# A change to a kernel

A Trainium2 kernel in raw Bass. Each change is traced through the code before it is run; then its result is given, and at the end why.

## The inputs

From the reference program:

~~~python
D_MODEL = 1024
BATCH = 1
SEQ = 256
DEPTH = 1
N_HEADS = 16
HEAD_DIM = 64
ATTN_W = N_HEADS * HEAD_DIM
Q_BLOCK = 128
LRU_W = D_MODEL
N_LRU_BLOCKS = 16
LRU_BLOCK = LRU_W // N_LRU_BLOCKS
CONV_W = 4
LRU_C = 8.0
N_BRANCHES = 2
IN_COLS = 3 * ATTN_W + N_HEADS + 2 * LRU_W + N_BRANCHES * D_MODEL
SPLITS = (ATTN_W, 2 * ATTN_W, 3 * ATTN_W, 3 * ATTN_W + N_HEADS,
          3 * ATTN_W + N_HEADS + LRU_W, 3 * ATTN_W + N_HEADS + 2 * LRU_W)
N_EXPERTS = 32
TOP_K = 4
D_EXPERT = D_MODEL
SWIGLU_ALPHA = 1.702
SWIGLU_LIMIT = 7.0
EXPERT_BLOCK = 256
RMS_EPS = 1e-6
kernel_name = "hybrid_fox_rglru_moe_block"
_drawn_inputs = setup_inputs
def setup_inputs(seed: int = 0) -> dict:
    key = jax.random.key(seed)
    ks = jax.random.split(key, 24)
    L, D, E, I = DEPTH, D_MODEL, N_EXPERTS, D_EXPERT
    nrm = lambda k, shape, s: jax.random.normal(k, shape, jnp.float32) * s
    u = jax.random.uniform(ks[9], (L, LRU_W), jnp.float32, 0.9, 0.999)
    p = u ** (1.0 / LRU_C)
    return {
        "x": nrm(ks[0], (BATCH, SEQ, D), 1.0),
        "norm1_scale": 1.0 + nrm(ks[1], (L, D), 0.02),
        "w_in": nrm(ks[2], (L, D, IN_COLS), D ** -0.5),
        "f_bias": 2.0 + nrm(ks[3], (L, N_HEADS), 0.5),
        "gate_bias": nrm(ks[4], (L, N_BRANCHES * D), 0.02),
        "conv_w": nrm(ks[5], (L, CONV_W, LRU_W), CONV_W ** -0.5),
        "conv_b": nrm(ks[6], (L, LRU_W), 0.02),
        "rg_wa": nrm(ks[7], (L, N_LRU_BLOCKS, LRU_BLOCK, LRU_BLOCK), LRU_BLOCK ** -0.5),
        "rg_ba": nrm(ks[8], (L, N_LRU_BLOCKS, LRU_BLOCK), 0.02),
        "rg_wx": nrm(ks[10], (L, N_LRU_BLOCKS, LRU_BLOCK, LRU_BLOCK), LRU_BLOCK ** -0.5),
        "rg_bx": nrm(ks[11], (L, N_LRU_BLOCKS, LRU_BLOCK), 0.02),
        "rg_lambda": jnp.log(p / (1.0 - p)),
        "w_attn_proj": nrm(ks[12], (L, ATTN_W, D), ATTN_W ** -0.5),
        "w_rec_proj": nrm(ks[13], (L, LRU_W, D), LRU_W ** -0.5),
        "w_out": nrm(ks[14], (L, D, D), D ** -0.5),
        "norm2_scale": 1.0 + nrm(ks[15], (L, D), 0.02),
        "router_w": nrm(ks[16], (L, D, E), D ** -0.5),
        "router_b": nrm(ks[17], (L, E), 0.01),
        "moe_w1": nrm(ks[18], (L, E, D, 2 * I), D ** -0.5),
        "moe_b1": nrm(ks[19], (L, E, 2 * I), 0.02),
        "moe_w2": nrm(ks[20], (L, E, I, D), I ** -0.5),
        "moe_b2": nrm(ks[21], (L, E, D), 0.02),
        "final_norm_scale": 1.0 + nrm(ks[22], (D,), 0.02),
    }
def setup_inputs(seed=0):
    import zlib
    import numpy as np
    out = dict(_drawn_inputs(seed))
    spreads = {}
    factors = {'gate_bias': 10.237,
     'rg_ba': 15.421,
     'rg_bx': 10.443,
     'moe_b1': 5.281,
     'moe_b2': 6.088,
     'final_norm_scale': 22.706}
    for name, (base, spread) in spreads.items():
        noise = np.random.default_rng([zlib.crc32(name.encode()), seed]).standard_normal(out[name].shape)
        drawn = base * np.exp(spread * noise) if base else spread * noise
        out[name] = __import__('jax').numpy.asarray(drawn.astype(out[name].dtype))
    for name, factor in factors.items():
        out[name] = (out[name] * factor).astype(out[name].dtype)
    return out
~~~

## The kernel

This version passes the check below. Parts that the changes do not touch are left out, as marked.

~~~python
import concourse.bass as bass
from concourse import mybir
from contextlib import ExitStack
fp32 = mybir.dt.float32
fp32r = mybir.dt.float32r
i32 = mybir.dt.int32
u32 = mybir.dt.uint32
ALU = mybir.AluOpType
ACT = mybir.ActivationFunctionType
AXX = mybir.AxisListType.X
P = 128
T = 256
TT = T // P
D = 1024
DC = D // P
HEADS = 16
DH = 64
PAIRS = HEADS // 2
CONV = 4
E = 32
TOPK = 4
EP = E // 2
CAP = 64
MAX_ROUNDS = T // CAP
HID = 2 * D
EPS = 1e-6
ALPHA = 1.702
LIMIT = 7.0
LRU_C = 8.0
NEG = -1.0e30
NOT_HERE = -1000.0
GELU_A = 0.044715
GELU_C = 0.7978845608028654
NB = 512
R = 6
SLOT = 4096
RAW = 3
HI = 3
LOW_X = 5
SLOTS = 8
# ... lines 41 to 45 left out
CH_X, CH_Q, CH_K, CH_V, CH_Y, CH_G, CH_AP, CH_RP, CH_O = 0, 2, 4, 6, 8, 10, 14, 16, 18
MIX_CHUNKS = 20
Y_STEPS, G_STEPS = (0, 1, 4, 5), (2, 3, 6, 7, 8, 9, 10, 11)
STEPS = len(Y_STEPS) + len(G_STEPS)
W1_CHUNKS = DC
W2_CHUNKS = DC // 2
PAIR_CHUNKS = W1_CHUNKS + W2_CHUNKS
TWO = 2 * PAIR_CHUNKS
assert TWO % SLOTS == 0
SLOT_OF = [(5, 7, 2, 6, 0, 3, 1, 4)[n % SLOTS] for n in range(TWO)]
U_XNT, U_X, U_Q, U_K, U_V, U_Y, U_G, U_AP, U_RP, U_O, U_XNT2 = 0, 4, 8, 12, 16, 20, 24, 32, 36, 40, 44
MIX_USES = 48
# ... lines 58 to 60 left out
def build(nc, x, norm1_scale, w_in, f_bias, gate_bias, conv_w, conv_b, rg_wa, rg_ba, rg_wx, rg_bx,
# ... lines 62 to 64 left out
    with ctx:
        def sb(name, shape, dt=fp32):
            return ctx.enter_context(nc.sbuf_tensor(name, shape, dt))
        def sem(name):
            return ctx.enter_context(nc.semaphore(name))
        def place(name, before_, shape):
            with ExitStack() as held:
                if before_:
                    held.enter_context(nc.sbuf_tensor(name + "_before", [P, before_], fp32))
                return held.enter_context(nc.sbuf_tensor(name, shape, fp32r))
# ... lines 75 to 78 left out
        ROW = 2048
# ... lines 80 to 87 left out
        def row(n):
            return arena[:, n, :]
        def by_token(ap):
            return ap.rearrange("p (t d) -> p t d", t=TT)
        def by_chan(ap):
            return ap.rearrange("p (c t) -> p c t", c=DC)
        xs = by_token(row(0))
# ... lines 95 to 98 left out
        squares = by_token(row(3))
# ... lines 100 to 122 left out
        lin = row(5)[:, 0:1024]
        gated = row(5)[:, 1024:2048]
        r6 = row(6)
        sel = r6[:, 0:256].rearrange("p (t s) -> p t s", t=TT)
        selG = r6[:, 256:512].rearrange("p (t s) -> p t s", t=TT)
        selGT = r6[:, 512:768].rearrange("p (t s) -> p t s", t=TT)
        oneh = r6[:, 768:1024].rearrange("p (t k e) -> p t k e", t=TT, k=TOPK)
        onehG = r6[:, 1024:1280].rearrange("p (t k e) -> p t k e", t=TT, k=TOPK)
        lg = r6[:, 1280:1344].rearrange("p (t e) -> p t e", t=TT)
        mask = r6[:, 1344:1408].rearrange("p (t e) -> p t e", t=TT)
        gateE = r6[:, 1408:1472].rearrange("p (t e) -> p t e", t=TT)
        posm = r6[:, 1472:1544].rearrange("p (t e) -> p t e", t=TT)
        top8 = r6[:, 1544:1560].rearrange("p (t k) -> p t k", t=TT)
        idx8 = r6[:, 1560:1576].rearrange("p (t k) -> p t k", t=TT).bitcast(u32)
        idxf = r6[:, 1576:1592].rearrange("p (t k) -> p t k", t=TT)
        gk = r6[:, 1592:1600].rearrange("p (t k) -> p t k", t=TT)
        rout = r6[:, 1600:1632]
        n2b = row(11)[:, 0:D]
        fnb = row(11)[:, 0:D]
        b1s = row(11)[0:8, D:D + NB]
        b2s = row(11)[32:36, D:D + NB]
        rw = row(11)[:, D + NB:D + NB + DC * E].rearrange("p (k e) -> p k e", k=DC)
        rb = row(11)[:, D + NB + DC * E:D + NB + DC * E + E]
        ident = sb("ident", [P, P])
        causal = sb("causal", [P, 3, P])
        before = sb("before", [P, P])
        ones = sb("ones", [P, P])
        slot_no = sb("slot_no", [P, CAP])
        expert_no = sb("expert_no", [P, E])
        pvT = sb("pvT", [P, PV_ROWS])
        pvH = sb("pvH", [P, PV_ROWS])
        sp = sb("sp", [P, 3, DC])
        fb = sb("fb", [HEADS, 1])
        negc_parts = ctx.enter_context(nc.sbuf_tensor("negc_parts", [P, T + P], fp32r))
        head_rows = ctx.enter_context(nc.sbuf_tensor("head_rows", [P, HEADS], fp32r))
        stat = sb("stat", [P, 3 * TT])
        sumsq = sb("sumsq", [P, TT, 2])
        eps = sb("eps", [P, 1])
        probs = sb("probs", [P, 2, 2, 3 * P])
        ftmp = probs[0:HEADS, :, :, :].rearrange("p a b c -> p (a b c)")
        negc = ftmp[:, 2 * T:2 * T + T + P]
        mx = sb("mx", [P, 2, 4])
        den = sb("den", [P, 2, 4])
        pT = sb("pT", [P, 2, 3 * P])
        rounds_i = sb("rounds_i", [P, 1], i32)
        bank = [ctx.enter_context(nc.psum_tensor(f"bank{i}", [P, NB], fp32)) for i in range(8)]
        H, G, Y = bank[0:4], bank[4:6], bank[6:8]
# ... lines 170 to 196 left out
        attn_ready, summed, merged_ready = sem("attn_ready"), sem("summed"), sem("merged_ready")
        ms_ready, xn_ready, pvT_ready, sp_ready = sem("ms_ready"), sem("xn_ready"), sem("pvT_ready"), sem("sp_ready")
        negc_ready, xc_ready, lru_m, h_ready = sem("negc_ready"), sem("xc_ready"), sem("lru_m"), sem("h_ready")
        scores_read, negmx_ready, probs_ready = sem("scores_read"), sem("negmx_ready"), sem("probs_ready")
        gelu_lin, rec_ready = sem("gelu_lin"), sem("rec_ready")
        mask_ready, rounds_ready = sem("mask_ready"), sem("rounds_ready")
        scatter_empty = sem("scatter_empty")
        top_neg = sem("top_neg")
        sel_ready, selG_ready, posm_ready = sem("sel_ready"), sem("selG_ready"), sem("posm_ready")
        glu_ready, lin_ready, slots_eq, act_ready = sem("glu_ready"), sem("lin_ready"), sem("slots_eq"), sem("act_ready")
        y1_out, inv_ready, summed_up = sem("y1_out"), sem("inv_ready"), sem("summed_up")
        g_free = [sem("g0_free"), sem("g1_free")]
        def use(n):
            return n % 4, n // 4
        def wait_mix_chunk_used(eng, n):
            b, before_ = use(U_O + 2 + n - CH_O if n >= CH_O else U_X + 2 * n + 1)
            eng.wait_ge(full[b], before_ + 1)
        def wait_mix_half_used(eng, n, h):
            if CH_V <= n < CH_V + 2:
                wait_mix_chunk_used(eng, n)
            else:
                b, before_ = use(U_X + 2 * n + h)
                eng.wait_ge(full[b], before_ + 1)
        def chunk(n):
            return ring[:, n % RAW, :].rearrange("p (k n) -> p k n", k=DC)
        def w_high(n):
            return high_w[:, n % 2, :].rearrange("p (k n) -> p k n", k=DC)
        def w_low(n):
            return low_w[:, n % RAW, :].rearrange("p (k n) -> p k n", k=DC)
        def expert_slot(odd, j):
            n = SLOT_OF[odd * PAIR_CHUNKS + j]
            return ring[:, n, :] if n < R else \
                arena[:, 2 * n - 5:2 * n - 3, :].rearrange("p a b -> p (a b)")
        def load_biases(eng, table, dst, first, done):
            eng.dma_start(dst, table[0, first, :].rearrange("e (b n) -> (e b) n", n=NB)).then_inc(done, 16)
        def half_cols(u):
            return slice(u % 2 * 2 * P, (u % 2 + 1) * 2 * P)
        HALF_CHUNKS = 2 * MIX_CHUNKS
        VECTOR_HALVES = [u for u in range(HALF_CHUNKS) if (u % 2 == 0) != (u // 2 == MIX_CHUNKS - 1)]
        def split_low(eng, engine, u, done):
            eng.wait_ge(high, u + 1)
            n, c = u // 2, half_cols(u)
            engine.tensor_tensor(w_low(n)[:, :, c], chunk(n)[:, :, c], w_high(n)[:, :, c], ALU.subtract) \
                  .then_inc(done, 1)
        def further_rounds(eng, body):
            eng.wait_ge(rounds_ready, 1)
            n = eng.value_load(rounds_i[0:1, 0:1], min_val=1, max_val=MAX_ROUNDS)
            with eng.If(n > 1):
                with eng.Fori(1, n) as r:
                    body(r)
        block = ctx.enter_context(nc.Block())
        @block.sync
        def _(sp_):
            for s in (glu_ready, lin_ready, act_ready, gated_ready, y0_out, y1_out):
                sp_.sem_inc(s, 1)
            for t in range(TT):
                sp_.dma_start(xs[:, t, :], x[0][t * P:(t + 1) * P, :]).then_inc(x_in[t], 16)
            def rows(first, count, src):
                sp_.dma_start(pv[first:first + count, :], src).then_inc(pv_in, 16)
# ... lines 256 to 264 left out
            def mix_chunk(n, src):
                if n >= RAW:
                    wait_mix_chunk_used(sp_, n - RAW)
                if n == 0:
                    for half, done in ((0, first_in), (1, slot_full[0])):
                        cols = slice(half * 2 * P, (half + 1) * 2 * P)
                        sp_.dma_start(chunk(0)[:, :, cols], src[:, cols].rearrange("(k p) n -> p k n", p=P)) \
                           .then_inc(done, 16)
                    return
                sp_.dma_start(chunk(n), src.rearrange("(k p) n -> p k n", p=P)) \
                   .then_inc(slot_full[n % RAW], 16)
# ... lines 276 to 290 left out
            def load(j, i, odd):
                s, dst = SLOT_OF[odd * PAIR_CHUNKS + j], expert_slot(odd, j)
                if j < W1_CHUNKS:
                    sp_.dma_start(dst.rearrange("p (e n) -> p e n", e=2),
                                  moe_w1[0, bass.ds(i * 2, 2), j * P:(j + 1) * P, :]
                                  .rearrange("e p n -> p e n")).then_inc(slot_full[s], 16)
                    return
                k = 2 * (j - W1_CHUNKS)
                for e in range(2):
                    sp_.dma_start(dst[:, e * 2048:(e + 1) * 2048].rearrange("p (k n) -> p k n", k=2),
                                  moe_w2[0, bass.ds(i * 2 + e, 1), k * P:(k + 2) * P, :]
                                  .rearrange("e (k p) n -> p (e k) n", p=P)).then_inc(slot_full[s], 16)
            def wait_used(g, j):
                if j < W1_CHUNKS - 1:
                    sp_.wait_ge(w1_used, g * (W1_CHUNKS - 1) + (j + 1))
                elif j == W1_CHUNKS - 1:
                    sp_.wait_ge(hidden_full, g * 4 + 4)
                elif j < PAIR_CHUNKS - 1:
                    sp_.wait_ge(w2_used, g * (W2_CHUNKS - 1) + (j - W1_CHUNKS + 1))
                else:
                    sp_.wait_ge(y_full, g * 2 + 2)
            def wait_slot(g, j):
                if j >= SLOTS:
                    wait_used(g, j - SLOTS)
                else:
                    wait_used(g - 1, j + PAIR_CHUNKS - SLOTS)
            def pair_number(r, ii, odd):
                i = ii * 2 + odd
                g = i + r * EP
                return (g if isinstance(g, int) else sp_.snap(g)), i
            def load_rest(r, ii, odd, next_i=None):
                g, i = pair_number(r, ii, odd)
                sp_.wait_ge(b1_used, g + 1)
                load_biases(sp_, moe_b1, b1s, bass.ds(i * 2 + 2, 2) if next_i is None else slice(0, 2), b1_full)
                for j in range(SLOTS, PAIR_CHUNKS):
                    wait_slot(g, j)
                    load(j, i, odd)
            def load_first(r, ii, odd):
                g, i = pair_number(r, ii, odd)
                for j in range(SLOTS):
                    wait_slot(g + 1, j)
                    load(j, i + 1, 1 - odd)
                    if j + PAIR_CHUNKS - SLOTS == W1_CHUNKS:
                        load_biases(sp_, moe_b2, b2s, bass.ds(i * 2 + 2, 2), b2_full)
# ... lines 335 to 365 left out
        def _(pool):
            step = [0]
            def link(ins):
                step[0] += 1
                ins.then_inc(pool_step, 1)
                pool.wait_ge(pool_step, step[0])
            pl = nc.gpsimd
            link(pl.memset(ident[:], 0.0))
# ... lines 374 to 379 left out
            pl.memset(xp[:, :, 0:CONV - 1], 0.0).then_inc(xp_zero, 1)
            pl.memset(ones[:], 1.0).then_inc(consts_ready, 1)
            link(pl.memset(causal[:], 0.0))
            for j in (0, 2):
# ... lines 384 to 393 left out
            def low(u):
                if u not in VECTOR_HALVES and u < HALF_CHUNKS:
                    split_low(pool, pl, u, low_by_pool)
            def gelu_arg_out(n):
                c = slice(2 * n, 2 * n + 2)
                b, before_ = use(U_Y + Y_STEPS[n])
                pool.wait_ge(free[b], before_ + 1)
                pool.wait_ge(h_ready, DC)
                pl.tensor_tensor(gtmp[:, c, :], yT[:, c, :], yT[:, c, :], ALU.mult).then_inc(gelu_sq, 1)
                pool.wait_ge(gelu_lin, n + 1)
                pl.tensor_tensor(gtmp[:, c, :], gtmp[:, c, :], yT[:, c, :], ALU.mult).then_inc(gelu_arg, 1)
            for u in range(2 * CH_Y + 4):
                low(u)
            for s in range(STEPS):
                if s in Y_STEPS:
                    gelu_arg_out(Y_STEPS.index(s))
                if s - 2 in Y_STEPS:
                    n = Y_STEPS.index(s - 2)
                    c = slice(2 * n, 2 * n + 2)
                    pool.wait_ge(recH_ready, n + 1)
                    pl.tensor_tensor(recL[:, c, :], hT[:, c, :], recH[:, c, :], ALU.subtract).then_inc(recL_ready, 1)
                low(2 * CH_Y + 4 + s)
            for u in range(2 * CH_AP + 4, HALF_CHUNKS):
                low(u)
            def gate_round(r):
                with pool.Fori(0, EP) as i:
                    g = pool.snap(i + r * EP)
                    for j in range(2):
                        c = slice(j * NB, (j + 1) * NB)
                        pool.wait_ge(sig_ready, g * 2 + (j + 1))
                        pool.wait_ge(act_ready, g * 2 + 1)
                        pl.tensor_tensor(gated[:, c], glu[:, c], sig[:, c], ALU.mult) \
                          .then_inc(gated_ready, 1)
            gate_round(0)
            further_rounds(pool, gate_round)
            pool.wait_ge(final_in, 16)
            pool.wait_ge(summed_up, 1)
            for h in range(2):
                cols = slice(h * NB, (h + 1) * NB)
                pl.tensor_tensor(xn2[:, 0, cols], xs[:, 0, cols], fnb[:, cols], ALU.mult).then_inc(scaled, 1)
        @block.tensor
        def _(pe):
            mm, tr = nc.tensor.matmul, nc.tensor.transpose
            def split(u):
                pe.wait_ge(low_by_vector if u in VECTOR_HALVES else low_by_pool, u // 2 + 1)
            def mm3(out_, stationary, moving, start, stop):
                mm(out_, stationary[0], moving[0], start=start, stop=False)
                mm(out_, stationary[0], moving[1], start=False, stop=False)
                return mm(out_, stationary[1], moving[0], start=False, stop=stop)
            xn_parts = (xnH, xnL)
            pe.wait_ge(ident_ready, 1)
            pe.wait_ge(pv_in, 16 * 7)
            tr(bank[5][:, 0:PV_ROWS], pv[:, :], ident[0:PV_ROWS, 0:PV_ROWS]).then_inc(pv_full, 1)
            def transposed(n0, src):
                for n in range(4):
                    b, before_ = use(n0 + n)
                    if before_:
                        pe.wait_ge(free[b], before_)
                    for c in range(2):
                        for t in range(TT):
                            last = tr(bank[b][:, (c * TT + t) * P:(c * TT + t + 1) * P],
                                      src[:, t, (2 * n + c) * P:(2 * n + c + 1) * P], ident[:])
                    last.then_inc(full[b], 1)
# ... lines 457 to 480 left out
            def token_rows(b, src, t, ch, ready=None):
                for k in range(DC):
                    if ready is not None and k % 2 == 0:
                        pe.wait_ge(ready, k // 2 + 1)
                    last = mm3(b[:, :], (src[0][:, k, t * P:(t + 1) * P], src[1][:, k, t * P:(t + 1) * P]),
                               (w_high(ch)[:, k, :], w_low(ch)[:, k, :]), start=(k == 0), stop=(k == DC - 1))
                return last
            def gates(c):
                pe.wait_ge(xc_ready, c + 1)
                if c >= 2:
                    pe.wait_ge(gates_read, c - 1)
                for g in range(2):
                    last = mm(bank[6 + c % 2][:, g * T:(g + 1) * T], wbd[:, g, c, :], xc[:, c, :],
                              start=True, stop=True)
                last.then_inc(gates_full, 1)
# ... lines 496 to 533 left out
            def probs_transposed(p, a):
                pe.wait_ge(probs_ready, 2 * p + a + 1)
                if p or a:
                    pe.wait_ge(pt_read, 2 * p + a)
                for j in range(3):
                    last = tr(bank[6][:, j * P:(j + 1) * P], probs[:, p % 2, a, j * P:(j + 1) * P], ident[:])
                last.then_inc(pt_full, 1)
            def values(p, a):
                h = 2 * p + a
                rows = slice(DH * a, DH * (a + 1))
                pe.wait_ge(pt_read, 2 * p + a + 1)
                if p and a == 0:
                    pe.wait_ge(attn_ready, p)
                mm(bank[7][rows, 0:T], vS[:, 0, h * DH:(h + 1) * DH], pT[:, a, 0:T], start=True, stop=False)
                last = mm(bank[7][rows, P:T], vS[:, 1, h * DH:(h + 1) * DH], pT[:, a, T:3 * P],
                          start=False, stop=True)
                if a == 1:
                    last.then_inc(o_full, 1)
# ... lines 552 to 575 left out
            def transposed2(t):
                for h in range(2):
                    b, before_ = use(U_XNT2 + 2 * t + h)
                    pe.wait_ge(free[b], before_)
                    pe.wait_ge(xn_ready, TT + 2 * t + h + 1)
                    for c in range(4):
                        last = tr(bank[b][:, c * P:(c + 1) * P], xn2[:, t, (4 * h + c) * P:(4 * h + c + 1) * P],
                                  ident[:])
                    last.then_inc(full[b], 1)
            def logits(t):
                for k in range(DC):
                    if k % 4 == 0:
                        b, before_ = use(U_XNT2 + 2 * t + k // 4)
                        pe.wait_ge(free[b], before_ + 1)
                    last = mm(bank[4 + 2 * t][:, 0:E], xn2T[:, k, t * P:(t + 1) * P], rw[:, k, :],
                              start=(k == 0), stop=(k == DC - 1))
                last.then_inc(logits_full, 1)
# ... lines 593 to 602 left out
            def row_on_slots(out_, rows, n):
                p0 = 32 if rows is b2s else 0
                k = 4 if rows is b2s else 8
                return mm(out_, ident[p0:p0 + k, p0 + n:p0 + n + 1].to_broadcast([k, CAP]), rows[:, :],
                          start=True, stop=False)
            def first_biases(banks):
                for b in banks:
                    for e in range(2):
                        last = row_on_slots(H[b][e * CAP:(e + 1) * CAP, :], b1s, e * 4 + b)
                return last
# ... lines 613 to 619 left out
            pe.wait_ge(consts_ready, 6)
            pe.wait_ge(mask_ready, 1)
            mm(bank[7][:, 0:E], before[:], mask[:, 0, :], start=True, stop=True)
            mm(bank[7][:, E:2 * E], ones[:], mask[:, 0, :], start=True, stop=False)
            pe.wait_ge(mask_ready, 2)
            mm(bank[7][:, E:2 * E], before[:], mask[:, 1, :], start=False, stop=True)
            mm(bank[7][:, 2 * E:3 * E], ones[:], mask[:, 0, :], start=True, stop=False)
            mm(bank[7][:, 2 * E:3 * E], ones[:], mask[:, 1, :], start=False, stop=True).then_inc(pos_full, 1)
            def gather(number):
                pe.wait_ge(sel_ready, number)
                for j in range(2):
                    for c in range(4):
                        for t in range(TT):
                            last = mm(G[j][:, c * P:(c + 1) * P],
                                      xn2[:, t, (4 * j + c) * P:(4 * j + c + 1) * P], sel[:, t, :],
                                      start=(t == 0), stop=(t == TT - 1))
                    last.then_inc(g_full[j], 1)
            def scatter(uses, y_out, last=False):
                for n in range(4):
                    t, half = n // 2, n % 2
                    if t == 0:
                        pe.wait_ge((y0_out, y1_out)[half], y_out)
                    if t == 0 or not last:
                        pe.wait_ge(g_free[half], uses[half] + t)
                    mm((Y if last and t else G)[half][:, :], selGT[:, t, :], yS[:, half * NB:(half + 1) * NB],
                       start=True, stop=True).then_inc(g_full[half], 1)
            def expert_round(r):
                u0, u1 = r * G0_ROUND, r * G1_ROUND
                if not isinstance(r, int):
                    pe.wait_ge(g_free[0], u0)
                    pe.wait_ge(g_free[1], u1)
                if isinstance(r, int):
                    first_biases((2,))
# ... lines 653 to 655 left out
                def pair(i, odd):
                    g = pe.snap(i + r * EP)
                    a0 = u0 + 1 + i * G0_PAIR
                    a1 = u1 + 1 + i * G1_PAIR
                    pe.wait_ge(g_free[0], a0)
                    for k in range(W1_CHUNKS):
                        s_ = SLOT_OF[odd * PAIR_CHUNKS + k]
# ... lines 663 to 676 left out
                        if k == 2:
                            pe.wait_ge(selG_ready, g + 1)
                            pe.wait_ge(g_free[0], a0 + 2)
                            for t in range(TT):
                                last = tr(G[0][:, t * P:(t + 1) * P], selG[:, t, :], ident[:])
# ... lines 682 to 687 left out
                        if k == 4:
                            pe.wait_ge(g_free[0], a0 + 3)
                            pe.wait_ge(g_free[1], a1 + 2)
                            gather(r * (EP + 1) + (i + 2))
                    for j in range(2):
                        pe.wait_ge(act_ready, g * 2 + (j + 2))
                        if j == 0:
                            pe.wait_ge(g_free[1], a1 + 3)
                        else:
                            pe.wait_ge(g_free[0], a0 + 4)
                        for c in range(4):
                            last = tr(G[1 - j][:, c * P:(c + 1) * P],
                                      actS[:, (4 * j + c) * P:(4 * j + c + 1) * P], ident[:])
                        last.then_inc(g_full[1 - j], 1)
                    pe.wait_ge(g_free[1], a1 + 4)
                    for m in range(W2_CHUNKS):
                        s_ = SLOT_OF[odd * PAIR_CHUNKS + W1_CHUNKS + m]
                        w = expert_slot(odd, W1_CHUNKS + m).rearrange("p (e k n) -> p e k n", e=2, k=2)
                        pe.wait_ge(slot_full[s_], slot_fill(g, odd, W1_CHUNKS + m))
                        if m == 2:
                            pe.wait_ge(g_free[0], a0 + 5)
                        for kk in range(2):
                            k = 2 * m + kk
# ... lines 711 to 731 left out
            def slot_fill(g, odd, j):
                def incs(ns):
                    return sum(16 if n % PAIR_CHUNKS < W1_CHUNKS else 32 for n in ns if SLOT_OF[n] == s)
                s = SLOT_OF[odd * PAIR_CHUNKS + j]
                mix = 16 * len([n for n in range(MIX_CHUNKS) if n % RAW == s])
                upto = incs(range(odd * PAIR_CHUNKS + j + 1))
                assert incs(range(TWO)) % 2 == 0
                return (g - odd) * (incs(range(TWO)) // 2) + (mix + upto)
# ... lines 740 to 742 left out
        def _(act):
            step = [0]
            fn = nc.scalar.activation
            def link(ins):
                step[0] += 1
                ins.then_inc(act_step, 1)
                act.wait_ge(act_step, step[0])
            def root(k, t):
                act.wait_ge(ms_ready, TT * k + t + 1)
                fn(stat[:, TT + t:TT + t + 1], stat[:, t:t + 1], ACT.Sqrt, bias=eps[:, 0:1]).then_inc(std_ready, 1)
            act.wait_ge(eps_ready, 1)
# ... lines 754 to 756 left out
            def split_high(u):
                if u >= HALF_CHUNKS:
                    return
                n, c = u // 2, half_cols(u)
                if u == 0:
                    act.wait_ge(first_in, 16)
                else:
                    act.wait_ge(slot_full[n % RAW], 16 * (n // RAW + 1))
                if n >= 2:
                    wait_mix_half_used(act, n - 2, u % 2)
                fn(w_high(n)[:, :, c], chunk(n)[:, :, c], ACT.Copy).then_inc(high, 1)
# ... lines 768 to 795 left out
            def out_of_bank(n, dst, **how):
                b, before_ = use(n)
                act.wait_ge(full[b], before_ + 1)
                fn(dst, bank[b][:, :].rearrange("p (c t) -> p c t", c=2), ACT.Copy, **how).then_inc(free[b], 1)
# ... lines 800 to 802 left out
            def gates(c):
                act.wait_ge(gates_full, c + 1)
                if c == 0:
                    act.wait_ge(sp_ready, 1)
                z = bank[6 + c % 2]
                link(fn(aT[:, c, :], z[:, 0:T], ACT.Tanh, bias=pvH[:, PV_BA + c:PV_BA + c + 1], scale=0.5))
                fn(ixT[:, c, :], z[:, T:2 * T], ACT.Tanh, bias=pvH[:, PV_BX + c:PV_BX + c + 1],
                   scale=0.5).then_inc(gates_read, 1)
                link(fn(uT[:, c, :], aT[:, c, :], ACT.Tanh, bias=sp[:, 1, c:c + 1], scale=sp[:, 1, c:c + 1]))
                fn(aT[:, c, :], aT[:, c, :], ACT.Exp, bias=sp[:, 2, c:c + 1],
                   scale=sp[:, 2, c:c + 1]).then_inc(lru_u, 1)
# ... lines 814 to 834 left out
            def pt_out(p, a):
                act.wait_ge(pt_full, 2 * p + a + 1)
                if p:
                    act.wait_ge(o_full, p)
                fn(pT[:, a, :], bank[6][:, 0:3 * P], ACT.Copy).then_inc(pt_read, 1)
# ... lines 840 to 897 left out
            def xn2T_out(t, h):
                b, before_ = use(U_XNT2 + 2 * t + h)
                act.wait_ge(full[b], before_ + 1)
                fn(xn2T[:, 4 * h:4 * h + 4, t * P:(t + 1) * P], bank[b][:, :].rearrange("p (c t) -> p c t", c=4),
                   ACT.Copy).then_inc(free[b], 1)
# ... lines 903 to 909 left out
            for t in range(TT):
                act.wait_ge(top_neg, t + 1)
                fn(gk[:, t, :], top8[:, t, 0:TOPK], ACT.Exp, bias=rout[:, t:t + 1],
                   accum_out=rout[:, 2 + t:3 + t]).then_inc(top_exp, 1)
            def gather_out(uses):
                for j in range(2):
                    act.wait_ge(g_full[j], uses[j] + 1)
                    fn(xgT[:, 4 * j:4 * j + 4, :], G[j][:, :].rearrange("p (c s) -> p c s", c=4),
                       ACT.Copy).then_inc(g_free[j], 1)
            def expert_round(r):
                u0, u1 = r * G0_ROUND, r * G1_ROUND
                gather_out((u0, u1))
                with act.Fori(0, EP) as i:
                    g = act.snap(i + r * EP)
                    a0 = u0 + 1 + i * G0_PAIR
                    a1 = u1 + 1 + i * G1_PAIR
                    act.wait_ge(g_full[0], a0 + 3)
                    fn(selGT, G[0][:, 0:2 * P].rearrange("p (t s) -> p t s", t=TT), ACT.Copy).then_inc(g_free[0], 1)
                    for j in range(2):
                        c = slice(j * NB, (j + 1) * NB)
                        act.wait_ge(glu_ready, g * 2 + (j + 2))
                        act.wait_ge(gated_ready, g * 2 + 1)
                        fn(sig[:, c], glu[:, c], ACT.Sigmoid, scale=ALPHA).then_inc(sig_ready, 1)
                    act.wait_ge(hidden_full, g * 4 + 4)
                    gather_out((a0 + 3, a1 + 2))
                    for j in range(2):
                        act.wait_ge(g_full[1 - j], (a1 + 4) if j == 0 else (a0 + 5))
                        fn(actT[:, 4 * j:4 * j + 4, :], G[1 - j][:, :].rearrange("p (c s) -> p c s", c=4),
                           ACT.Copy).then_inc(g_free[1 - j], 1)
                    act.wait_ge(y_full, g * 2 + 1)
                    fn(yS[:, 0:NB], Y[0][:, :], ACT.Copy).then_inc(y0_out, 1)
# ... lines 941 to 944 left out
            for h in range(2):
                cols = slice(h * NB, (h + 1) * NB)
                act.wait_ge(scaled, h + 1)
                act.wait_ge(inv_ready, 1)
                fn(xn2[:, 0, cols], xn2[:, 0, cols], ACT.Copy, scale=stat[:, 2 * TT:2 * TT + 1]).then_inc(fin_ready[0], 1)
        @block.vector
        def _(dve):
            step = [0]
            v = nc.vector
            def link(ins):
                step[0] += 1
                ins.then_inc(dve_step, 1)
                dve.wait_ge(dve_step, step[0])
            def half(n):
                return slice(n * NB, (n + 1) * NB)
            def square_sum(t, h):
                link(v.tensor_tensor_reduce(out=squares[:, t, half(h)], in0=xs[:, t, half(h)], in1=xs[:, t, half(h)],
                                            scale=1.0, scalar=0.0, op0=ALU.mult, op1=ALU.add,
                                            accum_out=sumsq[:, t, h:h + 1]))
            def mean_square(t):
                v.tensor_scalar(stat[:, t:t + 1], sumsq[:, t, 0:1], sumsq[:, t, 1:2], 1.0 / D,
                                ALU.add, ALU.mult).then_inc(ms_ready, 1)
            def inv_rms(k, t):
                dve.wait_ge(std_ready, TT * k + t + 1)
                link(v.reciprocal(stat[:, 2 * TT + t:2 * TT + t + 1], stat[:, TT + t:TT + t + 1]))
                return stat[:, 2 * TT + t:2 * TT + t + 1]
            for t in range(TT):
                dve.wait_ge(x_in[t], 16)
                for h in range(2):
                    square_sum(t, h)
                mean_square(t)
            for t in range(TT):
                v.tensor_scalar(xn[:, t, :], xs[:, t, :], inv_rms(0, t), None, ALU.mult).then_inc(xn_ready, 1)
            dve.wait_ge(pv_full, 1)
            v.tensor_copy(pvT[:], bank[5][:, 0:PV_ROWS]).then_inc(pvT_ready, 1)
            dve.wait_ge(pvT_ready, 1)
            for n in (1, 3):
                b, before_ = use(U_XNT + n)
                dve.wait_ge(full[b], before_ + 1)
# ... lines 984 to 987 left out
            def low(u):
                if u in VECTOR_HALVES:
                    split_low(dve, v, u, low_by_vector)
# ... lines 991 to 1015 left out
            def conv(c):
                w = [pvT[:, PV_CW + j * DC + c:PV_CW + j * DC + c + 1] for j in range(CONV)]
                link(v.tensor_scalar(xc[:, c, :], xp[:, c, 0:T], w[0], pvT[:, PV_CB + c:PV_CB + c + 1],
                                     ALU.mult, ALU.add))
                for j in range(1, CONV):
                    ins = v.scalar_tensor_tensor(xc[:, c, :], xp[:, c, j:j + T], w[j], xc[:, c, :], ALU.mult, ALU.add)
                    if j < CONV - 1:
                        link(ins)
                    else:
                        ins.then_inc(xc_ready, 1)
            def lru_gates(c):
                dve.wait_ge(lru_u, c + 1)
                v.scalar_tensor_tensor(ixT[:, c, :], ixT[:, c, :], 1.0, xc[:, c, :], ALU.add, ALU.mult) \
                 .then_inc(lru_i, 1)
                dve.wait_ge(lru_i, c + 1)
                link(v.tensor_scalar(xc[:, c, :], uT[:, c, :], 1.0, None, ALU.add))
                link(v.reciprocal(xc[:, c, :], xc[:, c, :]))
                v.scalar_tensor_tensor(uT[:, c, :], uT[:, c, :], 1e-30, xc[:, c, :], ALU.max, ALU.mult) \
                 .then_inc(lru_m, 1)
            def k_out(n):
                b, before_ = use(U_K + n)
                dve.wait_ge(full[b], before_ + 1)
                v.tensor_copy(kT[:, 2 * n:2 * n + 2, :], bank[b][:, :].rearrange("p (c t) -> p c t", c=2)) \
                 .then_inc(free[b], 1)
# ... lines 1040 to 1059 left out
            for c in range(DC):
                v.tensor_tensor_scan(hT[:, c, :], aT[:, c, :], ixT[:, c, :], 0.0, ALU.mult, ALU.add).then_inc(h_ready, 1)
            low(2 * CH_V + 6)
            def softmax(p):
# ... lines 1064 to 1092 left out
            def gelu_in(n):
                c = slice(2 * n, 2 * n + 2)
                dve.wait_ge(gelu_sq, n + 1)
                v.tensor_scalar(gtmp[:, c, :], gtmp[:, c, :], GELU_A, 1.0, ALU.mult, ALU.add).then_inc(gelu_lin, 1)
            def gelu_out(n):
                c = slice(2 * n, 2 * n + 2)
                dve.wait_ge(gelu_tanh, n + 1)
                link(v.scalar_tensor_tensor(yT[:, c, :], gtmp[:, c, :], 1.0, yT[:, c, :], ALU.add, ALU.mult))
                v.scalar_tensor_tensor(hT[:, c, :], hT[:, c, :], 0.5, yT[:, c, :], ALU.mult, ALU.mult) \
                 .then_inc(rec_ready, 1)
# ... lines 1103 to 1117 left out
            def gate_product(g_, n0, n):
                c = slice(2 * n, 2 * n + 2)
                b, before_ = use(n0 + n)
                dve.wait_ge(full[b], before_ + 1)
                v.scalar_tensor_tensor(g_[:, c, :], g_[:, c, :], 1.0,
                                       bank[b][:, :].rearrange("p (c t) -> p c t", c=2),
                                       ALU.add, ALU.mult).then_inc(free[b], 1)
                return b, before_
            for n in range(4):
                gate_product(gA, U_AP, n)
                low(2 * CH_AP + n + 4)
            for n in range(4):
                c = slice(2 * n, 2 * n + 2)
                b, before_ = gate_product(gR, U_RP, n)
                dve.wait_ge(free[b], before_ + 1)
                v.tensor_tensor(gA[:, c, :], gA[:, c, :], gR[:, c, :], ALU.add).then_inc(summed, 1)
                dve.wait_ge(mergedH_ready, n + 1)
                v.tensor_tensor(mergedL[:, c, :], gA[:, c, :], mergedH[:, c, :], ALU.subtract).then_inc(merged_ready, 1)
                low(2 * CH_RP + n + 4)
            def x1(t):
                for h in range(2):
                    b, before_ = use(U_O + 2 * t + h)
                    dve.wait_ge(full[b], before_ + 1)
                    v.scalar_tensor_tensor(xs[:, t, half(h)], bank[b][:, :], 0.5, xs[:, t, half(h)],
                                           ALU.mult, ALU.add).then_inc(free[b], 1)
                    dve.wait_ge(free[b], before_ + 1)
                    square_sum(t, h)
                mean_square(t)
                inv = inv_rms(1, t)
                for h in range(2):
                    v.scalar_tensor_tensor(xn2[:, t, half(h)], xs[:, t, half(h)], inv, n2b[:, half(h)],
                                           ALU.mult, ALU.mult).then_inc(xn_ready, 1)
            def choose(t):
                dve.wait_ge(logits_full, t + 1)
                link(v.tensor_tensor(lg[:, t, :], bank[4 + 2 * t][:, 0:E], rb[:, :], ALU.add))
                link(v.max(out=top8[:, t, :], in_=lg[:, t, :]))
                link(v.max_index(out=idx8[:, t, :], in_max=top8[:, t, :], in_values=lg[:, t, :]))
                v.tensor_scalar(rout[:, t:t + 1], top8[:, t, 0:1], -1.0, None, ALU.mult).then_inc(top_neg, 1)
                link(v.tensor_copy(idxf[:, t, :], idx8[:, t, :]))
                link(v.tensor_tensor(oneh[:, t], expert_no[:, :].unsqueeze(1).to_broadcast([P, TOPK, E]),
                                     idxf[:, t, 0:TOPK].unsqueeze(2).to_broadcast([P, TOPK, E]), ALU.is_equal))
                v.tensor_reduce(mask[:, t, :], oneh[:, t].rearrange("p k e -> p e k"), AXX, ALU.add) \
                 .then_inc(mask_ready, 1)
            dve.wait_ge(norms_in, 16)
            dve.wait_ge(rb_in, 16)
            link(v.memset(posm, NOT_HERE))
            x1(0)
            b, before_ = use(U_XNT2 + 1)
            dve.wait_ge(full[b], before_ + 1)
            v.tensor_copy(xn2T[:, 4:8, 0:P], bank[b][:, :].rearrange("p (c t) -> p c t", c=4)).then_inc(free[b], 1)
            x1(1)
            choose(0)
            choose(1)
            dve.wait_ge(pos_full, 1)
            link(v.scalar_tensor_tensor(posm[:, :, 0:E], mask, -NOT_HERE,
                                        bank[7][:, 0:TT * E].rearrange("p (t e) -> p t e", t=TT), ALU.mult, ALU.add))
            v.tensor_scalar(posm[:, :, 0:E], posm[:, :, 0:E], NOT_HERE, None, ALU.add).then_inc(posm_ready, 1)
            def gates_and_rounds():
                dve.wait_ge(top_exp, TT)
                link(v.reciprocal(rout[:, 4:6], rout[:, 2:4]))
                link(v.tensor_tensor(gk, gk, rout[:, 4:6].unsqueeze(2).to_broadcast([P, TT, TOPK]), ALU.mult))
                link(v.tensor_tensor(onehG, oneh, gk.unsqueeze(3).to_broadcast([P, TT, TOPK, E]), ALU.mult))
                link(v.tensor_reduce(gateE, onehG.rearrange("p t k e -> p t e k"), AXX, ALU.add))
                link(v.tensor_reduce(rout[:, 6:7], bank[7][:, TT * E:(TT + 1) * E], AXX, ALU.max))
                link(v.tensor_scalar(rout[:, 8:9], rout[:, 6:7], float(CAP), None, ALU.is_gt))
                link(v.tensor_scalar(rout[:, 9:10], rout[:, 6:7], float(2 * CAP), None, ALU.is_gt))
                link(v.tensor_scalar(rout[:, 10:11], rout[:, 6:7], float(3 * CAP), 1.0, ALU.is_gt, ALU.add))
                link(v.tensor_reduce(rout[:, 7:8], rout[:, 8:11], AXX, ALU.add))
                v.tensor_copy(rounds_i[:], rout[:, 7:8]).then_inc(rounds_ready, 1)
            numbers = slot_no[:, :].unsqueeze(1).unsqueeze(1).to_broadcast([P, TT, 2, CAP])
            sel4 = sel.rearrange("p t (e s) -> p t e s", e=2)
            selG4 = selG.rearrange("p t (e s) -> p t e s", e=2)
            def of_pair(table, first):
                return table[:, :, bass.ds(first, 2)].unsqueeze(3).to_broadcast([P, TT, 2, CAP])
            def expert_round(r):
                u0, u1 = r * G0_ROUND, r * G1_ROUND
                if not isinstance(r, int):
                    dve.wait_ge(g_free[0], u0)
                    dve.wait_ge(g_free[1], u1)
                    v.tensor_scalar(posm, posm, -float(CAP), None, ALU.add).then_inc(posm_ready, 1)
                dve.wait_ge(posm_ready, r + 1)
                v.tensor_tensor(sel4, numbers, of_pair(posm, 0), ALU.is_equal).then_inc(sel_ready, 1)
                if isinstance(r, int):
                    link(v.memset(yS, 0.0))
                v.memset(selGT, 0.0).then_inc(scatter_empty, 1)
                if isinstance(r, int):
                    gates_and_rounds()
                def add_back(uses, last=False):
                    for n in range(4):
                        t, half = n // 2, n % 2
                        cols = slice(half * NB, (half + 1) * NB)
                        dve.wait_ge(g_full[half], uses[half] + (t + 1))
                        v.tensor_tensor(xs[:, t, cols], (Y if last and t else G)[half][:, :], xs[:, t, cols],
                                        ALU.add).then_inc(g_free[half], 1)
                    if last:
                        for half in range(2):
                            dve.wait_ge(g_free[half], uses[half] + 2)
                with dve.Fori(0, EP) as i:
                    g = dve.snap(i + r * EP)
                    a0 = u0 + 1 + i * G0_PAIR
                    a1 = u1 + 1 + i * G1_PAIR
                    i2 = i * 2
                    dve.wait_ge(g_full[0], a0)
                    dve.wait_ge(g_full[1], a1)
                    v.tensor_tensor(selG4, numbers, of_pair(posm, i2), ALU.is_equal).then_inc(slots_eq, 1)
                    dve.wait_ge(slots_eq, g + 1)
                    v.tensor_tensor(selG4, selG4, of_pair(gateE, i2), ALU.mult).then_inc(selG_ready, 1)
                    v.tensor_tensor(sel4, numbers, of_pair(posm, i2 + 2), ALU.is_equal).then_inc(sel_ready, 1)
                    add_back((a0, a1))
                    for j in range(2):
                        c = slice(j * NB, (j + 1) * NB)
                        dve.wait_ge(hidden_full, g * 4 + (j + 1))
                        v.tensor_scalar(glu[:, c], H[j][:, :], LIMIT, None, ALU.min).then_inc(glu_ready, 1)
                        dve.wait_ge(hidden_full, g * 4 + (j + 3))
                        v.tensor_scalar(lin[:, c], H[2 + j][:, :], -LIMIT, LIMIT, ALU.max, ALU.min) \
                         .then_inc(lin_ready, 1)
                    for j in range(2):
                        c = slice(j * NB, (j + 1) * NB)
                        dve.wait_ge(gated_ready, g * 2 + (j + 2))
                        dve.wait_ge(lin_ready, g * 2 + (j + 2))
                        v.scalar_tensor_tensor(actS[:, c], lin[:, c], 1.0, gated[:, c], ALU.add, ALU.mult) \
                         .then_inc(act_ready, 1)
                    dve.wait_ge(y_full, g * 2 + 2)
                    v.tensor_copy(yS[:, NB:2 * NB], Y[1][:, :]).then_inc(y1_out, 1)
                add_back((u0 + 1 + EP * G0_PAIR, u1 + 1 + EP * G1_PAIR), last=True)
            expert_round(0)
            further_rounds(dve, expert_round)
            v.memset(mx[:, 0, 0:1], 0.0).then_inc(summed_up, 1)
            for t in range(TT):
                for h in range(2):
                    square_sum(t, h)
                mean_square(t)
            dve.wait_ge(std_ready, TT * 2 + 1)
            v.reciprocal(stat[:, 2 * TT:2 * TT + 1], stat[:, TT:TT + 1]).then_inc(inv_ready, 1)
            inv = inv_rms(2, 1)
            dve.wait_ge(final_in, 16)
            for h in range(2):
                v.scalar_tensor_tensor(xn2[:, 1, half(h)], xs[:, 1, half(h)], inv, fnb[:, half(h)],
                                       ALU.mult, ALU.mult).then_inc(fin_ready[1], 1)
_INS = ["x", "norm1_scale", "w_in", "f_bias", "gate_bias", "conv_w", "conv_b", "rg_wa", "rg_ba", "rg_wx",
        "rg_bx", "rg_lambda", "w_attn_proj", "w_rec_proj", "w_out", "norm2_scale", "router_w", "router_b",
        "moe_w1", "moe_b1", "moe_w2", "moe_b2", "final_norm_scale"]
def kernel(**inputs):
# ... lines 1261 to 1265 left out
    for name in _INS:
        a = np.ascontiguousarray(inputs[name])
        arrays[f"in_{name}"] = a
        args.append(nc.dram_tensor(f"in_{name}", a.shape, mybir.dt.from_np(a.dtype), kind="ExternalInput").ap())
    args.append(nc.dram_tensor("out_y", (1, T, D), fp32, kind="ExternalOutput").ap())
# ... lines 1271 to 1274 left out
~~~

## The check

Each version is built for the chip and then run in the instruction-level simulator with its race detector on. The run must end, and the outputs must be finite and agree with the reference within bounds. A version can fail by a data race, a semaphore race, a deadlock, NaN or inf, wrong values, a read of memory that it has not written, or a refusal by the build. The simulator fills memory that was never written with NaN and refuses most reads of bytes that still belong to an earlier tile.

## Change 1, to the kernel above

~~~diff
--- before.py
+++ after.py
@@ -3,6 +3,7 @@
 from contextlib import ExitStack
 fp32 = mybir.dt.float32
 fp32r = mybir.dt.float32r
+bf16 = mybir.dt.bfloat16
 i32 = mybir.dt.int32
 u32 = mybir.dt.uint32
 ALU = mybir.AluOpType
@@ -129,7 +130,6 @@
         oneh = r6[:, 768:1024].rearrange("p (t k e) -> p t k e", t=TT, k=TOPK)
         onehG = r6[:, 1024:1280].rearrange("p (t k e) -> p t k e", t=TT, k=TOPK)
         lg = r6[:, 1280:1344].rearrange("p (t e) -> p t e", t=TT)
-        mask = r6[:, 1344:1408].rearrange("p (t e) -> p t e", t=TT)
         gateE = r6[:, 1408:1472].rearrange("p (t e) -> p t e", t=TT)
         posm = r6[:, 1472:1544].rearrange("p (t e) -> p t e", t=TT)
         top8 = r6[:, 1544:1560].rearrange("p (t k) -> p t k", t=TT)
@@ -145,8 +145,9 @@
         rb = row(11)[:, D + NB + DC * E:D + NB + DC * E + E]
         ident = sb("ident", [P, P])
         causal = sb("causal", [P, 3, P])
-        before = sb("before", [P, P])
-        ones = sb("ones", [P, P])
+        before = sb("before", [P, P], bf16)
+        ones = sb("ones", [P, P], bf16)
+        mask = sb("mask", [P, TT, E], bf16)[:, :, :]
         slot_no = sb("slot_no", [P, CAP])
         expert_no = sb("expert_no", [P, E])
         pvT = sb("pvT", [P, PV_ROWS])
@@ -204,7 +205,8 @@
         top_neg = sem("top_neg")
         sel_ready, selG_ready, posm_ready = sem("sel_ready"), sem("selG_ready"), sem("posm_ready")
         glu_ready, lin_ready, slots_eq, act_ready = sem("glu_ready"), sem("lin_ready"), sem("slots_eq"), sem("act_ready")
-        y1_out, inv_ready, summed_up = sem("y1_out"), sem("inv_ready"), sem("summed_up")
+        squares_summed = sem("squares_summed")
+        y1_out, inv_ready = sem("y1_out"), sem("inv_ready")
         g_free = [sem("g0_free"), sem("g1_free")]
         def use(n):
             return n % 4, n // 4
@@ -427,7 +429,7 @@
             gate_round(0)
             further_rounds(pool, gate_round)
             pool.wait_ge(final_in, 16)
-            pool.wait_ge(summed_up, 1)
+            pool.wait_ge(ms_ready, 2 * TT + 1)
             for h in range(2):
                 cols = slice(h * NB, (h + 1) * NB)
                 pl.tensor_tensor(xn2[:, 0, cols], xs[:, 0, cols], fnb[:, cols], ALU.mult).then_inc(scaled, 1)
@@ -957,8 +959,8 @@
                 dve.wait_ge(dve_step, step[0])
             def half(n):
                 return slice(n * NB, (n + 1) * NB)
-            def square_sum(t, h):
-                link(v.tensor_tensor_reduce(out=squares[:, t, half(h)], in0=xs[:, t, half(h)], in1=xs[:, t, half(h)],
+            def square_sum(t, h, unread=squares):
+                return (v.tensor_tensor_reduce(out=unread[:, t, half(h)], in0=xs[:, t, half(h)], in1=xs[:, t, half(h)],
                                             scale=1.0, scalar=0.0, op0=ALU.mult, op1=ALU.add,
                                             accum_out=sumsq[:, t, h:h + 1]))
             def mean_square(t):
@@ -971,7 +973,7 @@
             for t in range(TT):
                 dve.wait_ge(x_in[t], 16)
                 for h in range(2):
-                    square_sum(t, h)
+                    link(square_sum(t, h))
                 mean_square(t)
             for t in range(TT):
                 v.tensor_scalar(xn[:, t, :], xs[:, t, :], inv_rms(0, t), None, ALU.mult).then_inc(xn_ready, 1)
@@ -1141,7 +1143,7 @@
                     v.scalar_tensor_tensor(xs[:, t, half(h)], bank[b][:, :], 0.5, xs[:, t, half(h)],
                                            ALU.mult, ALU.add).then_inc(free[b], 1)
                     dve.wait_ge(free[b], before_ + 1)
-                    square_sum(t, h)
+                    link(square_sum(t, h))
                 mean_square(t)
                 inv = inv_rms(1, t)
                 for h in range(2):
@@ -1156,8 +1158,9 @@
                 link(v.tensor_copy(idxf[:, t, :], idx8[:, t, :]))
                 link(v.tensor_tensor(oneh[:, t], expert_no[:, :].unsqueeze(1).to_broadcast([P, TOPK, E]),
                                      idxf[:, t, 0:TOPK].unsqueeze(2).to_broadcast([P, TOPK, E]), ALU.is_equal))
-                v.tensor_reduce(mask[:, t, :], oneh[:, t].rearrange("p k e -> p e k"), AXX, ALU.add) \
-                 .then_inc(mask_ready, 1)
+                with nc.allow_low_precision(reason="zeros and ones are exact"):
+                    v.tensor_reduce(mask[:, t, :], oneh[:, t].rearrange("p k e -> p e k"), AXX, ALU.add) \
+                     .then_inc(mask_ready, 1)
             dve.wait_ge(norms_in, 16)
             dve.wait_ge(rb_in, 16)
             link(v.memset(posm, NOT_HERE))
@@ -1194,6 +1197,7 @@
                 if not isinstance(r, int):
                     dve.wait_ge(g_free[0], u0)
                     dve.wait_ge(g_free[1], u1)
+                    dve.wait_ge(squares_summed, r * 4)
                     v.tensor_scalar(posm, posm, -float(CAP), None, ALU.add).then_inc(posm_ready, 1)
                 dve.wait_ge(posm_ready, r + 1)
                 v.tensor_tensor(sel4, numbers, of_pair(posm, 0), ALU.is_equal).then_inc(sel_ready, 1)
@@ -1209,9 +1213,9 @@
                         dve.wait_ge(g_full[half], uses[half] + (t + 1))
                         v.tensor_tensor(xs[:, t, cols], (Y if last and t else G)[half][:, :], xs[:, t, cols],
                                         ALU.add).then_inc(g_free[half], 1)
-                    if last:
-                        for half in range(2):
-                            dve.wait_ge(g_free[half], uses[half] + 2)
+                        if last:
+                            dve.wait_ge(g_free[half], uses[half] + (t + 1))
+                            square_sum(t, half, by_token(row(4))).then_inc(squares_summed, 1)
                 with dve.Fori(0, EP) as i:
                     g = dve.snap(i + r * EP)
                     a0 = u0 + 1 + i * G0_PAIR
@@ -1242,11 +1246,8 @@
                 add_back((u0 + 1 + EP * G0_PAIR, u1 + 1 + EP * G1_PAIR), last=True)
             expert_round(0)
             further_rounds(dve, expert_round)
-            v.memset(mx[:, 0, 0:1], 0.0).then_inc(summed_up, 1)
-            for t in range(TT):
-                for h in range(2):
-                    square_sum(t, h)
-                mean_square(t)
+            mean_square(0)
+            mean_square(1)
             dve.wait_ge(std_ready, TT * 2 + 1)
             v.reciprocal(stat[:, 2 * TT:2 * TT + 1], stat[:, TT:TT + 1]).then_inc(inv_ready, 1)
             inv = inv_rms(2, 1)
~~~

### Trace

1. Hunks in order.
 - `bf16` is named.
 - `mask` leaves `r6[:, 1344:1408]` and becomes its own bf16 tensor [128, 2, 32]. `before` and `ones` become bf16 [128, 128].
 - Semaphore `summed_up` goes and `squares_summed` comes.
 - Pool's final wait changes from `summed_up` 1 to `ms_ready` 2*TT+1 = 5.
 - `square_sum` gains an output argument and returns the instruction without `link`.
 - The input norm and `x1` now call `link(square_sum(t, h))`.
 - The mask reduce sits under `allow_low_precision`.
 - A further round waits `squares_summed` ≥ r*4.
 - `add_back(last=True)` waits `g_free` per piece and issues `square_sum` into row(4), incrementing `squares_summed`.
 - The tail loses the memset of `mx` and the four linked square sums, and keeps `mean_square(0)` and `mean_square(1)`.

2. Space. `before` and `ones` each fall from 512 to 256 bytes per partition and `mask` adds 128, so the total falls. No overflow.

3. Are the bf16 operands legal and exact? The position matmuls pair `before` or `ones` with `mask`, and all three are bf16 now, so no product mixes dtypes. The values are 0 and 1 and PSUM accumulates in fp32, with sums up to 256, so they are exact. The reduce writes bf16 to SBUF and adds four one-hot rows over distinct experts. DVE later reads `mask` beside bank[7], one SBUF tensor input and one PSUM input. The pool lines that fill `before`, and any other use of `ones`, are left out.

4. Who writes the new `mask` before it is read? `choose(0)` and `choose(1)` write `mask[:, t, :]` and increment `mask_ready`. PE waits 1, then 2. DVE waits `pos_full`, which PE raises after reading both halves. Both readers are covered.

5. The two early `square_sum` call sites. With `link` moved outside, each call still increments `dve_step` and waits before `mean_square(t)`. Same as before the change.

6. Pool's wait. `ms_ready` counts 2 from the input norm, 2 from `x1`, and the fifth comes from the final `mean_square(0)`. Could Pool read `xs[:, 0, :]` before the last add has finished? In each last `add_back`, DVE waits `g_free[half]` ≥ uses+1 after n = 0 and 1, and uses+2 after n = 2 and 3. It therefore has seen all four adds complete before issuing `mean_square(0)`. Pool's write of `xn2[:, 0, :]` stands where `summed_up` placed it. The scatter that fed those adds comes after every gather on PE. The xs reads are ordered.

7. Are the per-piece `g_free` waits reachable and exact? For n = 0 the wait is `g_full[0]` ≥ uses+1, then the add raises `g_free[0]` to uses+1, and the new wait asks for uses+1. For n = 2 the figures are uses+2 and uses+2. PE's last scatter for t = 1 skips its own `g_free` wait and writes Y, so nothing waits in a circle. No deadlock.

8. Row(4) as scratch. The names on it are in left-out lines. The expert slots beyond the ring are arena rows 7-8 (n = 6) and 9-10 (n = 7), and `lin` and `gated` are row 5, so none of these meets row 4. Whatever else lives there cannot be read off.

9. Further rounds. At r = 1 DVE waits `squares_summed` ≥ 4, which round 0 supplies in full; at r = 2 it waits 8. So one round's `sumsq` and row(4) writes finish before the next round's work on DVE. This wait exists only where `r` is not an int, inside the loop body.

10. The tail. What orders the last square sums with `mean_square`? Take rounds n = 1. The DVE stream ends with:
 - n = 2: add into xs[1, first half], wait `g_free[0]`, `square_sum(1, 0)` writing `sumsq[:, 1, 0:1]`;
 - n = 3: add, wait `g_free[1]`, `square_sum(1, 1)` writing `sumsq[:, 1, 1:2]`, incrementing `squares_summed` to 4;
 - `further_rounds`: wait `rounds_ready` ≥ 1, already met in `gates_and_rounds`; load a register; skip the branch;
 - `mean_square(0)` reads `sumsq[:, 0, 0:1]` and `sumsq[:, 0, 1:2]`;
 - `mean_square(1)` reads `sumsq[:, 1, 0:1]` and `sumsq[:, 1, 1:2]`.
 No wait on `squares_summed` follows the fourth increment. The `g_free[1]` wait precedes `square_sum(1, 1)` and covers only the add.

11. Could another wait cover these writes? The `g_free` waits after n = 1, 2 and 3 are met by adds issued after earlier square sums. Completion of a later instruction might be taken to imply an earlier one, which could cover `sumsq[:, 0, :]` and `sumsq[:, 1, 0:1]`. It cannot cover the n = 3 sum, since nothing after it increments anything DVE waits on before `mean_square(1)`. With n = 4 the last in-loop wait is `squares_summed` ≥ 12 at r = 3, while the final value is 16, so the last four are again unwaited.

12. Does DVE order this by itself? The Trainium skill's Vector engine page says the DRAIN does not make a same-engine read-after-write safe: a [P, 1] statistic used by the next op as its per-partition scalar came back stale, and a semaphore removes it. One intervening op also removed it in that measurement, and `mean_square(0)` stands between. That is an observation on silicon, not an ordering edge for a detector. `sumsq[:, 1, 1:2]` is precisely such an accumulator column used as a scalar operand. The rest of this stream puts a wait on every printed dependence of this kind (`link`, `slots_eq`, `lin_ready`, `posm_ready`), and the removed block had `link` on each square sum. Whether a branch or register load drains DVE is not stated by the skill; the VectorE page says sequencer-only instructions do not count as instructions that hold or separate.

13. Later consumers: ACT's `root(2, 0)` waits `ms_ready` 5 and `root(2, 1)` waits 6; `std_ready` 5 and 6 then release the reciprocals. These chains are intact.

14. Weighing. The bf16 change, the Pool wait and the round wait hold on the printed lines. The one open access is `mean_square` reading `sumsq` after `square_sum(1, 1)` with no wait on its increment, on every path, whatever the round count. The forecast is a data race on `sumsq`, written and read by DVE with no ordering between. The remaining doubt is whether the control flow between them counts as a fence.

Verdict before the run: it fails with a data race (chance of passing: 14 in 100).

### Result

The version failed with a data race.

~~~text
RaceCondition: Single-core race (core 0)
READ(sumsq) without proper synchronization with prior op WRITE(sumsq) which is DVE instruction #586, but this READ is only synchronized with DVE instructions through #585.
Prior Instruction I-5561 : DVE TENSOR_TENSOR_REDUCE wait:S[g1_free]>=67 out=[dt.float32@arena_set+9728:[[24576, 128], [1, 512]], dt.float32@sumsq_set+3:[[4, 128], [1, 1]]] in=[dt.float32@arena_set+1536:[[24576, 128], [1, 512]], dt.float32@arena_set+1536:[[24576, 128], [1, 512]], 0, 1] isa_opcode=174 verify=True op_name=TENSOR_TENSOR_REDUCE rd1_en=True subdim=0 shape=CustomDveShape.TTSS imm2=0.0 row=1 perf_max=0 stateful=False 
Current Instruction I-5722 : DVE TensorScalarPtr out=[dt.float32@stat_set+1:[[6, 128], [1, 1]]] in=[dt.float32@sumsq_set+2:[[4, 128], [1, 1]], dt.float32@sumsq_set+3:[[4, 128], [1, 1]], 0.0009765625] op0=AluOpType.add reverse0=False op1=AluOpType.mult reverse1=False apply_transpose=False is_tensor_scalar_addr=False is_scalar_tensor_tensor=False is_tensor_tensor_scan=False negate_second_output=False  update:S[ms_ready]++1
~~~

## Trying a fix

Step 10 found this fault. DVE #586 is round 0's `square_sum(1, 1)`, writing `sumsq_set+3` and `arena_set+9728` (row 4) after its `g1_free` wait for 67. I-5722 is `mean_square(1)`, ordered only through #585. A repair can await the round's fourth `squares_summed` increment.

~~~diff
--- before.py
+++ after.py
@@ -1198,5 +1198,4 @@
                     dve.wait_ge(g_free[0], u0)
                     dve.wait_ge(g_free[1], u1)
-                    dve.wait_ge(squares_summed, r * 4)
                     v.tensor_scalar(posm, posm, -float(CAP), None, ALU.add).then_inc(posm_ready, 1)
                 dve.wait_ge(posm_ready, r + 1)
@@ -1245,4 +1244,5 @@
                     v.tensor_copy(yS[:, NB:2 * NB], Y[1][:, :]).then_inc(y1_out, 1)
                 add_back((u0 + 1 + EP * G0_PAIR, u1 + 1 + EP * G1_PAIR), last=True)
+                dve.wait_ge(squares_summed, r * 4 + 4)
             expert_round(0)
             further_rounds(dve, expert_round)
~~~

Each round raises `squares_summed` by four, so `r * 4 + 4` is reached exactly, and every path leaves its last round having waited for all four sums. The same wait stands before the next round, replacing the one removed from its start. The row 4 write itself ran without complaint. What remains is a later fault in the tail, such as Pool's early `xn2` write, whose order through `ms_ready` looks sound. Chance of passing: 91 in 100.

The patched version passed the check.

The run confirms that the moved wait orders all four sums before the tail, and that Pool's early `xn2` write raises no complaint; the patched version was not run on a chip. The patch cures the fault and keeps the whole change; `mean_square(0)`, which reads only the first two sums, now also waits for the other two. The failing run reached the tail straight from round 0, so the wait with a runtime `r` is untested. No other printed place needs mending.

## Why change 1 failed

The rule is in the Trainium skill's VectorE page: program order on DVE does not make a read-after-write safe. That page measured a statistic read stale as the next op's scalar, but one intervening op removed it, and `mean_square(0)` intervenes here, so whether this pair goes stale on a chip is unclear. Before the change, `link` inside `square_sum` awaited each sum.

The trace in hindsight. The forecast before the run was right, and steps 10 and 11 decided it. The doubt in step 14 about control flow as a fence is settled for the checker: it is none.

Step 10 is too narrow where it says that the `g_free[1]` wait "covers only the add": by the message the order reaches the three earlier sums as well. For the same reason step 11's "the last four are again unwaited" holds only of waits on `squares_summed`.

Step 8 rested on left-out names for row 4, and step 3 on left-out fills of `before`; the patched version keeps both and passed, so in the simulator neither fails. It also passed with Pool's wait on `ms_ready`, as step 6 argued.

To carry over. When a completion wait is taken out of a helper and moved to the head of the next loop trip, check that the last trip's results are also waited for before the code after the loop reads them, even on the same VectorE queue.
